# A change to a kernel

A Trainium2 kernel in raw Bass. Each change is traced through the code before it is run; then its result is given, and at the end why.

## The inputs

From the reference program:

~~~python
D_MODEL = 1024
BATCH = 1
SEQ = 256
DEPTH = 1
ATTN_HEADS = 8
HEAD_DIM = 64
ATTN_W = ATTN_HEADS * HEAD_DIM
MOBA_BLOCK = 256
MOBA_TOPK = 3
Q_CHUNK = 64
POOL_GROUPS = 4
POOL_GROUP_W = 128
POOL_W = POOL_GROUPS * POOL_GROUP_W
POOL_WINDOWS = (2, 4, 8, 16)
NUM_BUCKETS = 32
MAX_DISTANCE = 128
D_FF = 2816
CONV_W = 3
EPS = 1e-6
IN_W = 3 * ATTN_W + POOL_W + 2 * D_MODEL
DEPTH_2 = 2
N_MIXERS = 2
A_Q_HEADS = D_MODEL // HEAD_DIM
A_KV_HEADS = A_Q_HEADS // 4
A_GROUP = A_Q_HEADS // A_KV_HEADS
WINDOW = 128
B_HEADS = D_MODEL // HEAD_DIM
BLOCK = 128
REL_BUCKETS = 32
REL_MAX_DIST = 128
FORGET_BIAS_INIT = 2.0
N_A_LAYERS = (DEPTH_2 + 1) // 2
N_B_LAYERS = DEPTH_2 // 2
A_IN = (A_Q_HEADS + 2 * A_KV_HEADS) * HEAD_DIM
B_IN = 3 * B_HEADS * HEAD_DIM + B_HEADS
_drawn_inputs = setup_inputs
def setup_inputs(seed=0):
    out = dict(first_inputs(seed))
    for name, value in second_inputs(seed + 1).items():
        if name != "x":
            out[name + "_2"] = value
    return out
def setup_inputs(seed=0):
    import zlib
    import numpy as np
    out = dict(_drawn_inputs(seed))
    spreads = {}
    factors = {'ada_b': 3.575,
     'norm1_g': 8.0,
     'q_norm_g': 8.0,
     'k_norm_g': 8.0,
     'rel_bias': 8.0,
     'pool_scale': 8.0,
     'w_branch_attn': 6.409,
     'norm2_g': 8.0,
     'conv_b': 8.0,
     'norm_g_2': 7.436,
     'swa_q_g_2': 8.0,
     'swa_k_g_2': 8.0,
     'swa_sink_2': 64.0,
     'fox_b_f_2': 28.769,
     'fox_q_g_2': 8.0,
     'fox_k_g_2': 8.0}
    for name, (base, spread) in spreads.items():
        noise = np.random.default_rng([zlib.crc32(name.encode()), seed]).standard_normal(out[name].shape)
        drawn = base * np.exp(spread * noise) if base else spread * noise
        out[name] = __import__('jax').numpy.asarray(drawn.astype(out[name].dtype))
    for name, factor in factors.items():
        out[name] = (out[name] * factor).astype(out[name].dtype)
    return out
~~~

## The kernel

This version passes the check below. Parts that the changes do not touch are left out, as marked.

~~~python
from contextlib import ExitStack
import numpy as np
import concourse.bass as bass
from concourse import mybir
F32 = mybir.dt.float32
F32R = mybir.dt.float32r
ALU = mybir.AluOpType
ACT = mybir.ActivationFunctionType
P = 128
D = 1024
T = 256
KD = D // P
FF = 2816
HD = 64
UNIT = 2048
CW = 256
NS = 5
FIT = FF // CW
# ... lines 19 to 21 left out
KINDS = ["moba", "conv", "ffn", "swa", "ffn", "ffn", "fox", "ffn"]
NST = len(KINDS)
# ... lines 24 to 27 left out
HEADS = {"moba": 8, "swa": 16, "fox": 16}
HEAD0 = [sum(HEADS.get(k, 0) for k in KINDS[:s]) for s in range(NST)]
QK_UNITS = {"moba": [0, 1, 2, 3]}
QK0 = [sum(len(QK_UNITS.get(k, [])) for k in KINDS[:s]) for s in range(NST)]
V_UNITS = {"moba": [4, 5]}
OUT_UNITS = {"moba": 20, "swa": 6, "fox": 12}
BLOCKS = {"swa": [2, 0, 1], "fox": [2, 0, 4, 3, 1, 5]}
NORMED = {"swa": [(0, 0), (1, 0), (0, 1), (1, 1), (2, 0), (2, 1)],
          "fox": [(0, 0), (1, 0), (0, 1), (1, 1), (3, 0), (3, 1), (4, 0), (4, 1)]}
VALUES = {"swa": [(0, 0), (0, 1)], "fox": [(2, 0), (2, 1), (5, 0), (5, 1)]}
# ... lines 38 to 41 left out
ROWS_FROM = {"swa": 12, "fox": 16}
ROWS_STEP = {"swa": 2, "fox": 7}
# ... lines 44 to 46 left out
PIECES = 4
CHUNKS_IN = [6, 6, 9, 3, 9, 9, 0, 2]
FFN_ORDER = ([(0, 0), (0, 1), (1, 0), (1, 1), (0, 2)]
             + [u for j in range(2, FIT - 2) for u in ((j, 0), (j, 1), (j - 1, 2))]
             + [(FIT - 2, 0), (FIT - 2, 1), (FIT - 1, 0), (FIT - 1, 1), (FIT - 3, 2), (FIT - 2, 2), (FIT - 1, 2)])
PIECES_AT, SUMS_AT, COLS_AT, GATES_AT = {}, {}, {}, {}
for s0, kind0 in enumerate(KINDS):
    w0, n0 = W0[s0], CHUNKS_IN[s0]
    if kind0 in ("conv", "ffn"):
# ... lines 56 to 69 stand in the diff
        COLS_AT.update({w0 + u: 1 for u in (11, 13, 15, 18, 20, 23)})
# ... lines 71 to 79 stand in the diff
K_IDENT, K_HEADS, K_TRI, K_MASK, K_DUP, K_INV, K_END = 0, 128, 256, 384, 640, 896, 960
WINDOWS = (2, 4, 8, 16)
# ... lines 82 to 88 left out
def build(nc, a, consts, buckets, out):
    ctx = ExitStack()
    with ctx:
# ... lines 92 to 96 left out
        lo_base = nc.sbuf_base
        lo = sb("lo", [P, NS, UNIT], F32R)
        raw = nc.alloc_sbuf_tensor_at("raw", [P, NS, UNIT], F32, offset=lo_base)
# ... lines 100 to 102 left out
        h_hi = sb("h_hi", [P, KD, T], F32R)
        h_lo = sb("h_lo", [P, KD, T], F32R)
        QT = sb("QT", [P, 8, T])
        KT = sb("KT", [P, 8, T])
# ... lines 107 to 117 stand in the diff
        ones = sb("ones", [P, P])
        f_w = sb("f_w", [P, KD, 16])
        f_hi = sb("f_hi", [P, KD, 16], F32R)
        f_lo = sb("f_lo", [P, KD, 16], F32R)
# ... lines 122 to 134 left out
        banks = [ctx.enter_context(nc.psum_tensor(f"bank{b}", [P, 512], F32)) for b in range(8)]
        A, G, M, S = banks[0:4], banks[4:6], banks[6], banks[7]
# ... lines 137 to 148 left out
        pool_w = KT[:, 4:6, :].rearrange("p a (b c) -> p (a b) c", b=2)
        rows = TB[:, 0:2, :].rearrange("p a (b c) -> p (a b) c", b=2)
# ... lines 151 to 157 stand in the diff
        pro = [by_rows(raw[:, n, :]) for n in range(1, 5)] + [
            by_rows(V[:, :, :].rearrange("p a b -> p (a b)")), by_rows(QT[:, :, :].rearrange("p a b -> p (a b)")),
            by_rows(TB[:, 8:16, :].rearrange("p a b -> p (a b)")), ada[:, :, :, :].rearrange("p a b c -> p (a b) c")]
# ... lines 161 to 167 stand in the diff
        rows_full, small_full, x_full = sem("rows_full"), sem("small_full"), sem("x_full")
        c_full, c_turned = sem("c_full"), sem("c_turned")
        rows_clear = sem("rows_clear")
        bias_out, bias_in = sem("bias_out"), sem("bias_in")
        forget_out, stored = sem("forget_out"), sem("stored")
# ... lines 173 to 198 left out
        lf_ready, cum_done, nft_ready = sem("lf_ready"), sem("cum_done"), sem("nft_ready")
        rows_ones = sem("rows_ones")
# ... lines 201 to 203 left out
        ohi_done, olo_done = sem("ohi_done"), sem("olo_done")
# ... lines 205 to 325 left out
        def _(pool):
# ... lines 327 to 333 left out
            over_partitions = lambda ap: bass.AP(tensor=ap.tensor, offset=ap.offset, ap=[[0, P], [1, 16]])
# ... lines 335 to 337 left out
            def by_distance(n, heads):
                src = bass.AP(tensor=scratch.tensor, offset=scratch.offset + n * 16 * 384,
                              ap=[[1, P], [384, heads], [1, T]])
                pool.dma_start(TB[:, 0:heads, :], src).then_inc(bias_in, 16)
            next_piece = 0
            def load_pieces(stages):
                nonlocal next_piece
                last = PIECES * sum(CHUNKS_IN[:stages])
                while next_piece < last:
# ... lines 347 to 352 left out
                    pool.dma_start(ada[:, n % 2, :, :], ada_columns(c)[:, 2 * q:2 * q + 2, :]).then_inc(ada_full[n % 2], 16)
# ... lines 354 to 368 stand in the diff
                pool.dma_start(scratch[n, 0:heads, :], table_rows[0:heads, n, :]).then_inc(bias_out, 16)
# ... lines 370 to 376 left out
            forget_rows()
            load_pieces(NST)
        @block.scalar
        def _(act):
            next_hi = 0
            def split_to(w):
                nonlocal next_hi
                while next_hi <= w and next_hi < W0[-1]:
                    n = next_hi
                    act.wait_ge(raw_full[n % NS], 16 * loads_to(n))
                    nc.scalar.activation(hi[:, n % NS, :], raw[:, n % NS, :], ACT.Copy).then_inc(hi_ready, 1)
                    next_hi += 1
                    if n - 1 in GATES_AT and KINDS[GATES_AT[n - 1][0]] in ("conv", "ffn"):
                        gate_copy(*GATES_AT[n - 1])
            def split_through(s, u):
                split_to(W0[s] + u)
# ... lines 393 to 413 left out
            def modulated(b, t):
                act.wait_ge(acol_ready, 2 * b + 2)
                for h in range(2):
# ... lines 417 to 420 left out
                    for i in range(4):
                        k = 4 * h + i
                        ins = nc.scalar.activation(hf[:, k, :], A[2 * t + h][:, P * i:P * (i + 1)], ACT.Identity,
                                                   bias=modc[:, b, k:k + 1], scale=acol[:, b, k:k + 1])
                    ins.then_inc(hf_ready, 1)
            def boundary(b):
# ... lines 427 to 430 left out
                split_to(W0[b] + 2)
                norm_stats(b, 1)
                split_to(W0[b] + 3)
# ... lines 434 to 440 left out
            def conv_step(s, j):
                gate_u, value_u = order_of(s, j, 0), order_of(s, j, 1)
# ... lines 443 to 448 left out
                    act.wait_ge(cmul_done, j)
# ... lines 450 to 456 stand in the diff
                convolve_last(2)
                convolve_last(3)
                split_to(value_u + 3 if j < FIT - 1 else W0[s + 1] + 1)
            def ffn_step(s, j):
                f = PLAIN_NO[s]
                last_up = order_of(s, j, 1)
                split_to(last_up + 1)
                for t in range(2):
                    if t == 0:
                        act.wait_ge(gu_done, FIT * f + j + 1)
# ... lines 467 to 472 stand in the diff
                                     ACT.Copy).then_inc(hid_hi_done, 1)
                split_to(last_up + 3 if j < FIT - 1 else W0[s + 1] + 1)
# ... lines 475 to 481 left out
            def q_std(s, q):
# ... lines 483 to 485 left out
                nc.scalar.activation(hstd[:, q % 2, :], A[1][:, 0:8], ACT.Sqrt, bias=eps[:, 0:1],
# ... lines 487 to 513 left out
            def block_root(s, e):
                act.wait_ge(bsum_done, N0[s] + e + 1)
                n = normed_heads(s, NORMED[KINDS[s]][e][0])
                nc.scalar.activation(hstd[:, e % 2, 0:n], hstd[:, e % 2, 0:n], ACT.Sqrt, bias=eps[:, 0:1],
                                     scale=1.0 / HD).then_inc(bstd_ready, 1)
# ... lines 519 to 523 left out
            def block_values(s, v):
# ... lines 525 to 527 left out
                src, dst = ((product_bank(s, b, t)[:, CW:2 * CW], V[:, t, 0:CW]) if kind == "swa" else
                            (product_bank(s, b, t)[:, :], V[:, t, 512 * (v // 2):512 * (v // 2 + 1)]))
                nc.scalar.activation(dst, src, ACT.Copy).then_inc(v_ready, 1)
            def exps(s, h):
                n = HEAD0[s] + h
# ... lines 533 to 537 left out
                if KINDS[s] == "swa":
                    ins = nc.scalar.activation(st[:, 6:8], st[:, 2:4], ACT.Exp, bias=sink[:, h:h + 1])
                ins.then_inc(exp_done, 1)
            def pt_copy(s, h):
                n = HEAD0[s] + h
# ... lines 543 to 546 left out
                if KINDS[s] != "fox":
# ... lines 548 to 550 left out
            def out_hi(s, pair):
                n = HEAD0[s] // 2 + pair
                act.wait_ge(pv_done, 2 * n + 2)
# ... lines 554 to 565 stand in the diff
            r128 = lambda ap: ap.rearrange("(r c) -> r c", c=P)
            for tile, first, src in [
# ... lines 568 to 598 left out
            for s, kind in enumerate(KINDS):
# ... lines 600 to 608 left out
                elif kind == "moba":
# ... lines 610 to 631 left out
                    for r in range(8):
# ... lines 633 to 640 left out
                        if r == 5:
                            for g in range(4):
                                act.wait_ge(pw_done, g // 2 * 2 + 2)
                                nc.scalar.activation(sq[:, g, :], A[g // 2][:, T * (g % 2):T * (g % 2 + 1)], ACT.Copy,
# ... lines 645 to 648 left out
                elif kind == "swa":
                    gate_copy(s, 0)
                    block_square(s, 0)
                    block_root(s, 0)
                    block_values(s, 0)
                    block_square(s, 1)
                    block_root(s, 1)
# ... lines 656 to 658 left out
                    block_root(s, 2)
# ... lines 660 to 664 left out
                    block_root(s, 3)
# ... lines 666 to 668 left out
                    split_through(s, 6)
                    for t in range(HEADS[kind] + 3):
# ... lines 671 to 685 stand in the diff
                else:
                    gate_copy(s, 0)
                    block_square(s, 0)
                    block_root(s, 0)
                    block_square(s, 1)
                    block_root(s, 1)
# ... lines 692 to 694 left out
                    block_root(s, 2)
# ... lines 696 to 703 left out
                    block_root(s, 3)
# ... lines 705 to 710 left out
                    split_through(s, 8)
                    for t in range(HEADS[kind] + 3):
                        attention_step(s, t)
                        if 3 <= t < 7:
                            block_evict(s, t + 1)
                        if 1 <= t < 5:
                            block_square(s, t + 3)
                            block_root(s, t + 3)
                        if t in (5, 6):
                            block_values(s, t - 3)
                        if t in (0, 1):
                            split_through(s, 9 + t)
                        elif t in (3, 5, 7, 8, 9, 11):
                            split_through(s, 11 + (3, 5, 7, 8, 9, 11).index(t))
                        elif t == 17:
# ... lines 726 to 728 left out
        def _(dve):
# ... lines 730 to 733 left out
            def ada_op(c, k, src):
# ... lines 735 to 737 left out
                if k == 0:
                    if c >= 2:
                        dve.wait_ge(ada_used, c - 1)
                    nc.vector.tensor_scalar(acc, src, c_act[:, col:col + 1], None, ALU.mult).then_inc(ada_step, 1)
                else:
                    dve.wait_ge(ada_step, before + k)
                    nc.vector.scalar_tensor_tensor(acc, in0=src, scalar=c_act[:, col:col + 1], in1=acc,
                                                   op0=ALU.mult, op1=ALU.add).then_inc(ada_step, 1)
# ... lines 746 to 754 left out
            def columns(count):
                nonlocal next_mod
                for _ in range(count):
                    c = next_mod
                    s, part, half = chunk_of(c)
                    n = 8 * part + 4 * half
                    bias = C_ADAB + 24 * s if s < 2 else C_ADAB2[(s - 2) // 3] + 24 * ((s - 2) % 3)
                    dve.wait_ge(ada_used, c + 1)
                    nc.vector.tensor_tensor(modc[:, s, n:n + 4], M[:, 0:4], cols[:, bias + n:bias + n + 4],
                                            ALU.add).then_inc(mod_ready, 1)
                    if part == 1:
                        gain = (C_N1, C_N2)[s] if s < 2 else C_NG2 + 8 * (s - 2)
                        dve.wait_ge(mod_ready, c + 1)
                        nc.vector.scalar_tensor_tensor(acol[:, s, 4 * half:4 * half + 4], in0=modc[:, s, n:n + 4],
                                                       scalar=1.0, in1=cols[:, gain + 4 * half:gain + 4 * half + 4],
                                                       op0=ALU.add, op1=ALU.mult).then_inc(acol_ready, 1)
                    next_mod += 1
            def split_to(w):
                nonlocal next_lo
                while next_lo <= w and next_lo < W0[-1]:
                    n = next_lo
                    dve.wait_ge(hi_ready, n + 1)
                    nc.vector.tensor_tensor(lo[:, n % NS, :], raw[:, n % NS, :],
                                            hi[:, n % NS, :].bitcast(F32), ALU.subtract).then_inc(lo_ready, 1)
                    next_lo += 1
                    pieces(PIECES_AT.get(n, 0))
                    columns(COLS_AT.get(n, 0))
            def split_through(s, u):
                split_to(W0[s] + u)
            def residual(s, t):
                by = 0.5 if s >= 2 and KINDS[s] == "ffn" else 1.0
                dve.wait_ge(gate_ready, 2 * s + 2)
                for h in range(2):
# ... lines 788 to 792 left out
                    nc.vector.scalar_tensor_tensor(y[:, h, :], in0=A[2 * t + h][:, :], scalar=by,
                                                   in1=gate[:, 512 * h:512 * (h + 1)],
                                                   op0=ALU.mult, op1=ALU.mult).then_inc(y_ready, 1)
# ... lines 796 to 801 left out
            def split_h(b, t):
                for h in range(2):
# ... lines 804 to 808 left out
                    nc.vector.tensor_tensor(h_lo[:, dst[0], dst[1]], hf[:, dst[0], :],
                                            h_hi[:, dst[0], dst[1]].bitcast(F32), ALU.subtract).then_inc(h_ready, 1)
            def boundary(b):
                residual(b - 1, 0)
                root(b, 0)
                split_to(W0[b] + 1)
                split_h(b, 0)
                residual(b - 1, 1)
                split_to(W0[b] + 2)
                root(b, 1)
                split_to(W0[b] + 3)
                split_h(b, 1)
            def conv_step(s, j):
                def taps(q0):
                    dve.wait_ge(cv_ready, 4 * j + q0 + 2)
                    for back, c0, ready in ((1, C_CONVW[1], tap_done), (2, C_CONVW[0], conv_done)):
                        for q in (q0, q0 + 1):
# ... lines 826 to 829 left out
                            nc.vector.scalar_tensor_tensor(cv[:, q, back:T], in0=u[:, 0:T - back],
                                                           scalar=cols[:, c0 + tile:c0 + tile + 1],
                                                           in1=cv[:, q, back:T], op0=ALU.mult, op1=ALU.add
# ... lines 833 to 839 stand in the diff
                nc.vector.tensor_tensor(prod, sil[:, j % 2, :, :], cv[:, 2:4, :], ALU.mult).then_inc(cmul_done, 1)
                dve.wait_ge(cmul_done, j + 1)
                nc.vector.tensor_copy(hid_hi[:, j % 3, :, :], prod).then_inc(hid_hi_done, 1)
                dve.wait_ge(hid_hi_done, hid_count(s, j))
                nc.vector.tensor_tensor(hid_lo[:, j % 3, :, :], prod, hid_hi[:, j % 3, :, :].bitcast(F32),
                                        ALU.subtract).then_inc(hid_ready, 1)
                split_to(last_up + 3 if j < FIT - 1 else W0[s + 1])
            def mul(s, j, t):
                n = 2 * (FIT * PLAIN_NO[s] + j) + t + 1
                dve.wait_ge(silu_ready, n)
                nc.vector.tensor_tensor(prod[:, t, :], sil[:, 0, t, :], gu_bank(j, t)[:, CW:2 * CW],
                                        ALU.mult).then_inc(mul_done, 1)
            def ffn_step(s, j):
# ... lines 853 to 858 stand in the diff
                nc.vector.tensor_tensor(hid_lo[:, j % 3, :, :].rearrange("p a b -> p (a b)"), S[:, :],
                                        hid_hi[:, j % 3, :, :].rearrange("p a b -> p (a b)").bitcast(F32),
                                        ALU.subtract).then_inc(hid_ready, 1)
                split_to(last_up + 3 if j < FIT - 1 else W0[s + 1])
# ... lines 863 to 866 left out
            def q_norm(s, u):
# ... lines 868 to 870 left out
                is_q, n = {"moba": (u < 2, u % 2), "swa": (u >= 2, u - 2 if u >= 2 else 0),
                           "fox": (u % 2 == 0, u // 2)}[kind]
                gain = C_GAIN + {"moba": 0, "swa": 2, "fox": 4}[kind] + (0 if is_q else 1)
# ... lines 874 to 876 left out
                if is_q and kind != "fox":
                    dst = dst[:, :, ::-1]
                nc.vector.scalar_tensor_tensor(dst, in0=split4(bank_of(s, u)[:, :]), scalar=cols[:, gain:gain + 1],
                                               in1=split4(std[:, q % 2, :]), op0=ALU.mult, op1=ALU.mult).then_inc(qk_ready, 1)
# ... lines 881 to 885 left out
            def block_norm(s, e):
# ... lines 887 to 894 left out
                if n == 8:
                    src, dst = (ap.rearrange("p (a b) -> p a b", b=HD) for ap in (src, dst))
                    nc.vector.tensor_tensor(dst, src, by.unsqueeze(2).to_broadcast([P, 8, HD]), ALU.mult).then_inc(bn_ready, 1)
                else:
# ... lines 899 to 901 left out
                    nc.vector.tensor_tensor(dst.rearrange("p (a c b) -> p a c b", a=4, c=2), src, by,
                                            ALU.mult).then_inc(bn_ready, 1)
            def max_of(s, h):
# ... lines 905 to 908 left out
                most = nsink[:, h:h + 1] if kind == "swa" else -LOWEST
# ... lines 910 to 915 left out
            def normalise(s, h):
                n = HEAD0[s] + h
                st, pr = stat[:, n % 3, :], P_of[n % 3]
                dve.wait_ge(exp_done, n + 1)
                if KINDS[s] == "swa":
                    nc.vector.tensor_tensor(st[:, 4:6], st[:, 4:6], st[:, 6:8], ALU.add).then_inc(den_ready, 1)
                    dve.wait_ge(den_ready, HEAD0[s] + 2 * h + 1)
                nc.vector.reciprocal(st[:, 4:6], st[:, 4:6]).then_inc(den_ready, 1)
                dve.wait_ge(den_ready, n + 1 + (h + 1 if KINDS[s] == "swa" else 16 if KINDS[s] == "fox" else 0))
                nc.vector.tensor_scalar(pr[:, 0:P], pr[:, 0:P], st[:, 4:5], None, ALU.mult)
                nc.vector.tensor_scalar(pr[:, P:384], pr[:, P:384], st[:, 5:6], None, ALU.mult).then_inc(nm_done, 1)
            def out_lo(s, pair):
                n = HEAD0[s] // 2 + pair
                dve.wait_ge(ohi_done, n + 1)
                nc.vector.tensor_tensor(o_lo[:, pair, :], value_bank(2 * pair), o_hi[:, pair, :].bitcast(F32),
                                        ALU.subtract).then_inc(olo_done, 1)
            def attention_step(s, t):
                kind = KINDS[s]
                nh = HEADS[kind]
                if t < nh:
# ... lines 936 to 943 stand in the diff
                nonlocal pool_steps
# ... lines 945 to 947 left out
            def pool_branch(g):
# ... lines 949 to 958 left out
                step(nc.vector.tensor_tensor(mean, have[:, 0:16], kon[:, K_INV + 16 * g:K_INV + 16 * (g + 1)], ALU.mult))
                dst = std[:, g // 2, T * (g % 2):T * (g % 2 + 1)]
                nc.vector.tensor_tensor(dst[:, 0:16], mean, src[:, 0:16], ALU.subtract)
                nc.vector.scalar_tensor_tensor(dst[:, 16:T], in0=have[:, 16:T], scalar=1.0 / w, in1=src[:, 16:T],
                                               op0=ALU.mult, op1=ALU.subtract).then_inc(pool_ready, 1)
            def merge(half, splits):
# ... lines 965 to 972 left out
                for n in pair:
                    nc.vector.tensor_tensor(ma(n), A[n % 2][:, :], flat(TB[:, 8 + 2 * n:10 + 2 * n, :]),
                                            ALU.mult).then_inc(merge_a, 1)
                split_through(0, splits)
                dve.wait_ge(unit_done, base + 18 + 2 * half)
                for n in pair:
                    gate_p = (QT if n < 2 else KT)[:, 4 + 2 * (n % 2):6 + 2 * (n % 2), :]
                    nc.vector.tensor_tensor(mb(n), A[2 + n % 2][:, :], flat(gate_p), ALU.mult).then_inc(merge_b, 1)
# ... lines 981 to 986 left out
                for n in pair:
                    dve.wait_ge(merge_hi, n + 1)
                    nc.vector.tensor_tensor(flat(h_lo[:, 2 * n:2 * n + 2, :]), ma(n),
                                            flat(h_hi[:, 2 * n:2 * n + 2, :]).bitcast(F32), ALU.subtract).then_inc(merged, 1)
# ... lines 991 to 1006 left out
            nc.vector.tensor_scalar(cols[:, C_GAIN:C_GAIN + 6:2], cols[:, C_GAIN:C_GAIN + 6:2], HD ** -0.5, None,
                                    ALU.mult).then_inc(cols_done, 1)
            columns(4)
            split_to(0)
            split_h(0, 0)
            split_h(0, 1)
            split_to(1)
            for s, kind in enumerate(KINDS):
# ... lines 1015 to 1017 left out
                if kind == "conv":
                    for j in range(FIT):
                        conv_step(s, j)
                elif kind == "ffn":
                    for j in range(FIT):
                        ffn_step(s, j)
                elif kind == "moba":
                    dve.wait_ge(f_hi_done, 1)
                    nc.vector.tensor_tensor(f_lo[:, :, :], f_w[:, :, :], f_hi[:, :, :].bitcast(F32), ALU.subtract).then_inc(f_lo_done, 1)
# ... lines 1027 to 1029 left out
                        if u:
                            q_norm(s, u - 1)
# ... lines 1032 to 1038 stand in the diff
                        if t == 3:
                            split_through(s, 7)
# ... lines 1041 to 1043 left out
                    for r in range(8):
# ... lines 1045 to 1047 left out
                        if r == 6:
# ... lines 1049 to 1054 left out
                            nc.vector.tensor_tensor(pl, pm, ph.bitcast(F32), ALU.subtract).then_inc(pool_split, 1)
# ... lines 1056 to 1060 left out
                    split_to(W0[s + 1])
                elif kind == "swa":
                    nc.vector.tensor_scalar(nsink[:, :], sink[:, :], -1.0, None, ALU.mult)
# ... lines 1064 to 1070 left out
                    split_through(s, 5)
                    block_sums(s, 3)
# ... lines 1073 to 1085 stand in the diff
                    block_norm(s, 0)
                    block_sums(s, 1)
# ... lines 1088 to 1093 left out
                    nc.vector.tensor_tensor(fz[:, 0, :], A[0][:, 0:32], fb[:, :, :].rearrange("p a b -> p (a b)"),
                                            ALU.add).then_inc(fz_ready, 1)
                    dve.wait_ge(fz_ready, 1)
                    nc.vector.scalar_tensor_tensor(fz[:, 1, :], in0=fz[:, 0, :], scalar=-1.0, in1=fz[:, 0, :],
                                                   op0=ALU.mult, op1=ALU.min).then_inc(fz_ready, 1)
                    dve.wait_ge(f_ln, 1)
                    nc.vector.scalar_tensor_tensor(fz[:, 4, :], in0=fz[:, 0, :], scalar=0.0, in1=fz[:, 3, :],
                                                   op0=ALU.min, op1=ALU.subtract).then_inc(lf_ready, 1)
                    block_sums(s, 3)
# ... lines 1103 to 1112 stand in the diff
                            block_norm(s, t + 2)
                        if t in (0, 1, 3, 4, 6, 8, 9, 10, 12):
                            split_through(s, 8 + (0, 1, 3, 4, 6, 8, 9, 10, 12).index(t))
                    split_to(W0[s + 1])
# ... lines 1117 to 1119 left out
        def _(pe):
# ... lines 1121 to 1130 left out
            def take(w):
                if w in GATES_AT:
                    gate_rows(*GATES_AT[w])
                sums(SUMS_AT.get(w, 0))
# ... lines 1135 to 1167 left out
            def sums(count):
                nonlocal reduced
                for _ in range(count):
                    c = reduced
                    pe.wait_ge(ada_step, 8 * (c + 1 if c < PRO_DVE else c + 1 - PRO_CHUNKS + PRO_DVE))
                    if c:
                        pe.wait_ge(mod_ready, c)
                    if turned:
                        pe.wait_ge(gate_ready, turned)
                    for i in range(4):
                        ins = mm(M[:, i:i + 1], ada_sum[:, c % 2, P * i:P * (i + 1)], ones[:, 0:1], start=True, stop=True)
                    ins.then_inc(ada_used, 1)
                    reduced += 1
# ... lines 1181 to 1216 left out
            def last_downs(s):
                last = FIT - 1
                down(s, last - 1, 0)
                down(s, last, 0)
                down(s, last - 2, 1).then_inc(unit_done, 1)
                down(s, last - 1, 1).then_inc(unit_done, 1)
                if s < NST - 1:
                    turn_x(s + 1, 0)
                down(s, last, 1).then_inc(unit_done, 1)
# ... lines 1226 to 1240 left out
            def turn_hidden(s, j):
                for t in range(2):
                    pe.wait_ge(mul_done, 2 * (FIT * PLAIN_NO[s] + j) + t + 1)
# ... lines 1244 to 1319 left out
            def block_rows(s, b, t, first, last):
                kind = KINDS[s]
                bank = product_bank(s, b, t)
                for k in range(first, last):
                    w = W0[s] + 2 * b + k // 4
                    if k % 4 == 0:
                        if t == 0:
                            take(w)
                        pe.wait_ge(h_ready, 4 * s + 2 * t + k // 4 + 1)
                    if k == 0 and b >= 2:
                        r = 2 * (b - 2) + t
                        before = (t, 0) if b == 2 else (2 + (r - 3) // 2, (r - 3) % 2)
                        if r == 2:
                            pe.wait_ge(mod_ready, reduced)
                            pe.wait_ge(gate_ready, turned)
                        elif before in NORMED[kind]:
                            pe.wait_ge(bn_ready, N0[s] + NORMED[kind].index(before) + 1)
                        if r != 2 and before in VALUES[kind]:
                            pe.wait_ge(v_ready, V0[s] + VALUES[kind].index(before) + 1)
                    wh, wl = unit_of(w, 4)
                    xk_hi, xk_lo = h_hi[:, k, P * t:P * (t + 1)], h_lo[:, k, P * t:P * (t + 1)]
                    mm(bank[:, :], xk_hi, wh[:, k % 4, :], start=k == 0, stop=False, skip_group_check=True)
                    mm(bank[:, :], xk_hi, wl[:, k % 4, :], start=False, stop=False, skip_group_check=True)
                    ins = mm(bank[:, :], xk_lo, wh[:, k % 4, :], start=False, stop=k == KD - 1, skip_group_check=True)
                    if t and k % 4 == 3:
                        ins.then_inc(unit_done, 1)
                    elif k == KD - 1:
                        ins.then_inc(prod_done, 1)
            def turn_block(s, e):
                pe.wait_ge(bn_ready, N0[s] + e + 1)
                if e:
                    pe.wait_ge(bk_ready, N0[s] + e)
                for i in range(4):
                    ins = nc.tensor.transpose(S[:, P * i:P * (i + 1)], std[:, e % 2, P * i:P * (i + 1)], ident)
                ins.then_inc(bt_done, 1)
            def step_rows(s, t):
                kind = KINDS[s]
                first = ROWS_FROM[kind] + ROWS_STEP[kind] * t
                for r in range(first, min(first + ROWS_STEP[kind], 2 * KD * (len(BLOCKS[kind]) - 2))):
                    n = r // KD
                    block_rows(s, 2 + n // 2, n % 2, r % KD, r % KD + 1)
            def logits(s, h):
# ... lines 1362 to 1367 stand in the diff
                    pe.wait_ge(v_ready, V0[s] + 3 + h - SWITCH)
                L, row = logit_bank(h), HD * (h % 2)
                q = QT[row:row + HD, h // 2, :]
                k = (KT[row:row + HD, 4 + h // 4, :] if KINDS[s] == "swa" else KT[row:row + HD, h // 2, :])
                if KINDS[s] != "fox":
# ... lines 1373 to 1379 stand in the diff
                mm(L[:, P:384], f_q[:, P:T], f_k, start=False, stop=True, skip_group_check=True).then_inc(qk_done, 1)
            def turn(s, h):
                n = HEAD0[s] + h
# ... lines 1383 to 1388 left out
            def values(s, h):
                kind = KINDS[s]
                n = HEAD0[s] + h
                pair = n // 2
                pe.wait_ge(ptc_done, n + 1)
                if h % 2 == 0 and pair >= 1:
                    pe.wait_ge(olo_done, pair)
                if kind == "moba" and h % 4 == 0:
                    pe.wait_ge(v_ready, V0[s] + h // 4 + 1)
                elif h == 0:
                    pe.wait_ge(v_ready, V0[s] + 2)
                if h == SWITCH:
                    pe.wait_ge(mod_ready, reduced)
                    pe.wait_ge(gate_ready, turned)
                v = h // 4 if kind == "swa" else h
                row = HD * (h % 2)
                Z, pt = value_bank(h), PT_of[n % 2]
                mm(Z[row:row + HD, 0:T], V[:, 0, HD * v:HD * (v + 1)], pt[:, 0:T], start=True, stop=False,
                   skip_group_check=True)
                mm(Z[row:row + HD, P:T], V[:, 1, HD * v:HD * (v + 1)], pt[:, T:384], start=False, stop=True,
                   skip_group_check=True).then_inc(pv_done, 1)
            def attention_step(s, t):
                nh = HEADS[KINDS[s]]
                if t == 0:
                    logits(s, 0)
                if t + 1 < nh:
# ... lines 1415 to 1420 stand in the diff
                if t == 0:
                    take(w)
                pe.wait_ge(olo_done, HEAD0[s] // 2 + max(2 * o + 2, SWITCH // 2 if t else 0))
                if o == 0:
                    pe.wait_ge(am_done, HEAD0[s] + SWITCH)
# ... lines 1426 to 1428 left out
            def steps(s, turns):
                kind = KINDS[s]
                for t in range(HEADS[kind] + 3):
                    if t == 0:
                        step_rows(s, 0)
                        pe.wait_ge(bk_ready, N0[s] + 4)
                    attention_step(s, t)
                    if t in turns:
                        turn_block(s, 4 + turns.index(t))
                    if t:
                        step_rows(s, t)
                    if t == 10:
                        step_out(s, 0, 0)
                    elif t == 13:
                        step_out(s, 1, 0)
                    elif t == 14:
# ... lines 1445 to 1453 stand in the diff
                step_out(s, 3, 1)
            def q_unit(s, u):
# ... lines 1456 to 1459 left out
                if kind == "swa" and u == 5:
# ... lines 1461 to 1468 left out
            def out_units(s, xh, xl):
                first = W0[s] + OUT_UNITS[KINDS[s]]
                for o, t in [(0, 0), (0, 1), (1, 0), (2, 0), (3, 0), (1, 1), (2, 1), (3, 1)]:
                    if t == 0:
                        take(first + o)
                    elif o == 3:
# ... lines 1475 to 1510 left out
            for s, kind in enumerate(KINDS):
# ... lines 1512 to 1514 left out
                elif kind == "conv":
                    conv(s)
                elif kind == "moba":
# ... lines 1518 to 1522 left out
                    for t in range(HEADS[kind] + 3):
# ... lines 1524 to 1526 left out
                        if t < 6:
# ... lines 1528 to 1530 left out
                            else:
                                if t == 2:
                                    pe.wait_ge(v_ready, V0[s] + 1)
# ... lines 1534 to 1541 stand in the diff
                        else:
                            pe.wait_ge(sig_ready, r - 1)
                        half(base + 8 + r, G[r % 2], 0)
                        half(base + 8 + r, G[r % 2], 1)
                        if r == 5:
                            pe.wait_ge(pool_ready, 4)
                            for g in range(4):
                                mm(A[g // 2][:, T * (g % 2):T * (g % 2 + 1)], pool_w[:, g, :],
                                   std[:, g // 2, T * (g % 2):T * (g % 2 + 1)], start=True, stop=True).then_inc(pw_done, 1)
                    pe.wait_ge(pool_split, 1)
                    for m in range(4):
# ... lines 1553 to 1558 left out
                        for n in range(4):
                            for k in range(4):
                                ins = product(A[2 * (m % 2) + n // 2][:, T * (n % 2):T * (n % 2 + 1)],
# ... lines 1562 to 1566 left out
                else:
                    block_rows(s, 0, 0, 0, KD)
                    gate_rows(s, 0)
                    block_rows(s, 1, 0, 0, 4)
                    turn_x(s, 1)
# ... lines 1572 to 1588 stand in the diff
                        for k in range(KD):
                            ins = product(A[0][:, 16 * t:16 * (t + 1)], h_hi[:, k, P * t:P * (t + 1)],
# ... lines 1591 to 1598 stand in the diff
                    mm(A[1][0:16, P:T], lf[:, 0:16], ones[:, :], start=True, stop=False)
                    mm(A[1][0:16, P:T], lf[:, 16:32], tri, start=False, stop=True).then_inc(cum_done, 1)
                    block_rows(s, 2, 0, 0, KD)
                    turn_block(s, 2)
# ... lines 1603 to 1609 stand in the diff
    i, j = np.arange(P)[:, None], np.arange(P)[None, :]
# ... lines 1611 to 1619 left out
def bucket_tables():
    t = np.zeros((33, 2, 384), np.float32)
    for n, window in enumerate((T, P)):
        for x in range(384):
# ... lines 1624 to 1626 left out
            elif d < 16:
# ... lines 1628 to 1644 left out
~~~

## The check

Each version is built for the chip and then run in the instruction-level simulator with its race detector on. The run must end, and the outputs must be finite and agree with the reference within bounds. A version can fail by a data race, a semaphore race, a deadlock, NaN or inf, wrong values, a read of memory that it has not written, or a refusal by the build. The simulator fills memory that was never written with NaN and refuses most reads of bytes that still belong to an earlier tile.

## Change 1, to the kernel above

~~~diff
--- before.py
+++ after.py
@@ -56,14 +56,16 @@
         at = [3 + (p0 * 27 // (4 * n0) if n0 > 4 else p0) for p0 in range(4 * n0)]
         for u0 in at:
             PIECES_AT[w0 + u0] = PIECES_AT.get(w0 + u0, 0) + 1
-        due = [at[4 * c0 + 3] + 2 for c0 in range(n0)]
-        free = [u0 for u0 in range(at[7] + 5, 33) if not any(0 < u0 - u1 <= 2 for u1 in due)]
-        turns = (free[0], next(u0 for u0 in free if u0 >= free[0] + 2))
+        turns, at_sums = [], []
+        for u1 in (at[4 * c0 + 3] + 2 for c0 in range(n0)):
+            if len(at_sums) > 1 and len(turns) < 2 and u1 >= at_sums[-1] + 3:
+                turns.append(u1)
+                u1 += 2
+            at_sums.append(u1)
+            SUMS_AT[w0 + u1] = 1
+            COLS_AT[w0 + min(u1 + 1 + (u1 - 2 not in turns), 32)] = 1
+        turns += [at_sums[-1] + 3 + 3 * i0 for i0 in range(2)][len(turns):]
         GATES_AT[w0 + turns[0]], GATES_AT[w0 + turns[1]] = (s0, 0), (s0, 1)
-        for u1 in due:
-            u1 += 2 * (u1 in turns)
-            SUMS_AT[w0 + u1] = 1
-            COLS_AT[w0 + min(u1 + 2, 32)] = 1
     elif kind0 == "moba":
         PIECES_AT.update({w0 + u: 1 + (u in (8, 9, 10, 11, 13, 15, 16, 17, 18)) for u in range(4, 19)})
         SUMS_AT.update({w0 + u: 1 for u in (9, 11, 13, 16, 18, 21)})
@@ -71,9 +73,10 @@
         GATES_AT[w0 + 15], GATES_AT[w0 + 20] = (s0, 0), (s0, 1)
     elif kind0 == "swa":
         PIECES_AT[w0 + 4] = 2
-PIECES_STEP = {"moba": (), "swa": range(0, 8), "fox": ()}
-SUMS_STEP = {"moba": (), "swa": (1, 5, 9), "fox": ()}
-COLS_STEP = {"moba": (), "swa": (2, 6, 10), "fox": ()}
+PIECES_STEP = {"moba": (), "swa": range(8, 16), "fox": ()}
+SUMS_STEP = {"moba": (), "swa": (1,), "fox": ()}
+COLS_STEP = {"moba": (), "swa": (2,), "fox": ()}
+SUMS_LAST = {"swa": 2, "fox": 0}
 C_ADAB, C_N1, C_N2, C_NG2 = 0, 64, 72, 80
 C_ADAB2, C_CONVB, C_PSCALE, C_GAIN = (128, 256), 200, 244, 248
 C_CONVW = (328, 384, 428)
@@ -107,11 +110,15 @@
         V = sb("V", [P, 2, D])
         o_hi = sb("o_hi", [P, 8, T], F32R)
         o_lo = sb("o_lo", [P, 8, T], F32R)
+        tb_base = nc.sbuf_base
         TB = sb("TB", [P, 16, T])
+        f_rows = nc.alloc_sbuf_tensor_at("f_rows", [P, 16, T], F32R, offset=tb_base)
         sq = sb("sq", [P, 4, T])
         std = sb("std", [P, 2, 512])
         hstd = sb("hstd", [P, 2, 8])
+        tn_base = nc.sbuf_base
         tn = sb("tn", [P, 4, T])
+        f_parts = nc.alloc_sbuf_tensor_at("f_parts", [16, 4, T], F32R, offset=tn_base)
         work = sb("work", [P, 2048])
         cols = sb("cols", [P, 512])
         kon = sb("kon", [P, K_END])
@@ -151,7 +158,6 @@
         tables = tn[0:33, 0:3, :].rearrange("p a b -> p (a b)")
         table_rows = V[0:16, 0, 0:768].rearrange("p (a b) -> p a b", a=2)
         c_rows = std[0:16, 0, 0:P]
-        F_rows = tn[0:16, 2:4, :]
         hf = tn[:, :, :].rearrange("p a (b c) -> p (a b) c", b=2)
         squares = sq[:, :, :].rearrange("p (a b) c -> p a (b c)", a=2)
         by_rows = lambda ap: ap.rearrange("p (k n) -> p k n", k=4)
@@ -161,7 +167,7 @@
         def xn(t, h):
             return work[:, D * t + 512 * h:D * t + 512 * (h + 1)]
         scratch = nc.dram_tensor("bias_by_distance", (2, 16, 384), F32).ap()
-        scratch_f = nc.dram_tensor("forget_rows", (2, 16, T), F32).ap()
+        scratch_f = nc.dram_tensor("forget_rows", (4, 16, T), F32R).ap()
         raw_full = [sem(f"raw_full{n}") for n in range(NS)]
         pro_full = [sem(f"pro_full{n}") for n in range(8)]
         ada_full = [sem(f"ada_full{n}") for n in range(2)]
@@ -354,15 +360,15 @@
                     next_piece += 1
             def forget_rows():
                 pool.wait_ge(am_done, HEAD0[6])
-                nc.gpsimd.memset(TB[0:66, :, :], 1.0).then_inc(rows_ones, 1)
+                nc.gpsimd.memset(f_rows[0:68, :, :].bitcast(F32), 1.0).then_inc(rows_ones, 1)
                 pool.wait_ge(rows_ones, 1)
-                pool.wait_ge(nft_ready, 1)
-                pool.dma_start(scratch_f.rearrange("n h t -> h n t"), F_rows).then_inc(forget_out, 16)
+                pool.wait_ge(nft_ready, 4)
+                pool.dma_start(scratch_f.rearrange("n h t -> h n t"), f_parts[:, :, :]).then_inc(forget_out, 16)
                 pool.wait_ge(forget_out, 16)
                 for odd in range(2):
                     for n in range(2):
-                        pool.dma_start(TB[64 * odd + 1 - n:64 * odd + 2 - n, 8 - 8 * n:16 - 8 * n, :],
-                                       scratch_f[n:n + 1, odd:16:2, :]).then_inc(bias_in, 16)
+                        pool.dma_start(f_rows[64 * odd + 2 - 2 * n:64 * odd + 4 - 2 * n, 8 - 8 * n:16 - 8 * n, :],
+                                       scratch_f[2 * n:2 * n + 2, odd:16:2, :]).then_inc(bias_in, 16)
             pool.wait_ge(bias_rows, 1)
             for n in range(2):
                 heads = (8, 16)[n]
@@ -450,7 +456,7 @@
                 act.wait_ge(unit_done, gate_u + 1)
                 convolve_last(0)
                 convolve_last(1)
-                split_to(value_u + 1)
+                split_to(value_u + 2 if 0 < j < FIT - 2 else value_u + 1)
                 act.wait_ge(conv_done, 4 * j + 2)
                 nc.scalar.activation(sil[:, j % 2, :, :], cv[:, 0:2, :], ACT.Silu).then_inc(csilu_ready, 1)
                 act.wait_ge(unit_done, value_u + 1)
@@ -467,6 +473,8 @@
                     else:
                         act.wait_ge(unit_done, last_up + 1)
                     nc.scalar.activation(sil[:, 0, t, :], gu_bank(j, t)[:, 0:CW], ACT.Silu).then_inc(silu_ready, 1)
+                    if j == 0 and t == 0:
+                        split_to(last_up + 3)
                 split_to(last_up + 2)
                 act.wait_ge(hid_turned, FIT * f + j + 1)
                 nc.scalar.activation(hid_hi[:, j % 3, :, :].rearrange("p a b -> p (a b)"), S[:, :],
@@ -554,12 +562,12 @@
                 nc.scalar.activation(o_hi[:, pair, :], value_bank(2 * pair), ACT.Copy).then_inc(ohi_done, 1)
             def attention_step(s, t):
                 nh = HEADS[KINDS[s]]
+                if 0 <= t - 3 < nh and (t - 3) % 2:
+                    out_hi(s, (t - 3) // 2)
                 if t < nh:
                     exps(s, t)
                 if 0 <= t - 2 < nh:
                     pt_copy(s, t - 2)
-                if 0 <= t - 3 < nh and (t - 3) % 2:
-                    out_hi(s, (t - 3) // 2)
             act.wait_ge(c_turned, 1)
             nc.scalar.activation(c_act[:, :], S[:, 0:16], ACT.Silu).then_inc(c_done, 1)
             act.wait_ge(rows_clear, 1)
@@ -671,15 +679,14 @@
                         attention_step(s, t)
                         if t == 0:
                             block_root(s, 4)
-                        elif t == 1:
+                        elif t == 2:
                             block_evict(s, 4)
-                        elif t == 2:
                             block_square(s, 5)
                             block_root(s, 5)
-                        elif t == 4:
+                        elif t == 5:
                             block_evict(s, 5)
-                        elif t in (3, 5, 7, 9):
-                            split_through(s, 7 + (t - 3) // 2)
+                        if t in (1, 3, 5, 7):
+                            split_through(s, 7 + (t - 1) // 2)
                         elif t == 17:
                             split_through(s, 11)
                     split_through(s, NUNITS[kind] + 1)
@@ -833,7 +840,7 @@
                                                            ).then_inc(ready, 1)
                 last_up = order_of(s, j, 1)
                 taps(0)
-                split_to(last_up + 1)
+                split_to(last_up + 2 if 0 < j < FIT - 2 else last_up + 1)
                 taps(2)
                 dve.wait_ge(csilu_ready, j + 1)
                 dve.wait_ge(conv_done, 4 * j + 4)
@@ -853,6 +860,8 @@
                 last_up = order_of(s, j, 1)
                 split_to(last_up + 1)
                 mul(s, j, 0)
+                if j == 0:
+                    split_to(last_up + 3)
                 mul(s, j, 1)
                 split_to(last_up + 2)
                 dve.wait_ge(hid_hi_done, hid_count(s, j))
@@ -936,8 +945,8 @@
                     max_of(s, t)
                 if 0 <= t - 1 < nh:
                     normalise(s, t - 1)
-                if 0 <= t - 4 < nh and (t - 4) % 2:
-                    out_lo(s, (t - 4) // 2)
+                if 0 <= t - 3 < nh and (t - 3) % 2:
+                    out_lo(s, (t - 3) // 2)
                 columns(int(t in COLS_STEP[kind]))
                 pieces(int(t in PIECES_STEP[kind]))
             def step(ins):
@@ -1032,7 +1041,7 @@
                     split_through(s, 5)
                     q_norm(s, 3)
                     dve.wait_ge(bias_in, 16)
-                    for t in range(HEADS[kind] + 4):
+                    for t in range(HEADS[kind] + 3):
                         attention_step(s, t)
                         if t == 1:
                             split_through(s, 6)
@@ -1073,13 +1082,14 @@
                     block_norm(s, 3)
                     pieces(2)
                     dve.wait_ge(bias_in, 32)
-                    for t in range(HEADS[kind] + 4):
+                    for t in range(HEADS[kind] + 3):
                         attention_step(s, t)
                         if t in (0, 3):
                             block_sums(s, 4 + t // 3)
                             block_norm(s, 4 + t // 3)
-                        if t in (2, 4, 6, 8, 10):
-                            split_through(s, 6 + (t - 2) // 2)
+                        if t in (1, 2, 4, 6, 8):
+                            split_through(s, 6 + t // 2)
+                    columns(2)
                     split_to(W0[s + 1])
                 else:
                     block_sums(s, 0)
@@ -1103,10 +1113,17 @@
                     block_norm(s, 3)
                     split_through(s, 6)
                     dve.wait_ge(cum_done, 1)
-                    nc.vector.tensor_copy(F_rows[:, 0, :], A[1][0:16, 0:T])
-                    nc.vector.tensor_scalar(F_rows[:, 1, :], A[1][0:16, 0:T], -1.0, None, ALU.mult).then_inc(nft_ready, 1)
+                    nc.vector.tensor_copy(f_parts[:, 0, :], A[1][0:16, 0:T]).then_inc(nft_ready, 1)
+                    dve.wait_ge(nft_ready, 1)
+                    nc.vector.tensor_tensor(f_parts[:, 1, :], A[1][0:16, 0:T], f_parts[:, 0, :].bitcast(F32),
+                                            ALU.subtract).then_inc(nft_ready, 1)
+                    nc.vector.tensor_scalar(f_parts[:, 2, :], f_parts[:, 0, :].bitcast(F32), -1.0, None,
+                                            ALU.mult).then_inc(nft_ready, 1)
+                    dve.wait_ge(nft_ready, 2)
+                    nc.vector.tensor_scalar(f_parts[:, 3, :], f_parts[:, 1, :].bitcast(F32), -1.0, None,
+                                            ALU.mult).then_inc(nft_ready, 1)
                     split_through(s, 7)
-                    for t in range(HEADS[kind] + 4):
+                    for t in range(HEADS[kind] + 3):
                         attention_step(s, t)
                         if 2 <= t < 6:
                             block_sums(s, t + 2)
@@ -1362,6 +1379,8 @@
                 n = HEAD0[s] + h
                 if n >= 2:
                     pe.wait_ge(am_done, n - 1)
+                if h == 0 and KINDS[s] == "fox":
+                    pe.wait_ge(bias_in, 96)
                 if h == SWITCH:
                     pe.wait_ge(bk_ready, N0[s] + len(NORMED[KINDS[s]]))
                 if h in (SWITCH, SWITCH + 1) and KINDS[s] == "fox":
@@ -1373,7 +1392,7 @@
                     mm(L[:, 0:P], q[:, 0:P], k[:, 0:P], start=True, stop=True)
                     mm(L[:, P:384], q[:, P:T], k, start=True, stop=True).then_inc(qk_done, 1)
                     return
-                f_q, f_k = TB[row:row + 2, 8 + h // 2, :], TB[row:row + 2, h // 2, :]
+                f_q, f_k = f_rows[row:row + 4, 8 + h // 2, :], f_rows[row:row + 4, h // 2, :]
                 mm(L[:, 0:P], q[:, 0:P], k[:, 0:P], start=True, stop=False, skip_group_check=True)
                 mm(L[:, 0:P], f_q[:, 0:P], f_k[:, 0:P], start=False, stop=True, skip_group_check=True)
                 mm(L[:, P:384], q[:, P:T], k, start=False, stop=False, skip_group_check=True)
@@ -1415,6 +1434,8 @@
                     logits(s, t + 1)
                 if 0 <= t - 2 < nh:
                     turn(s, t - 2)
+                if 0 <= t - 3 < nh:
+                    values(s, t - 3)
                 sums(int(t in SUMS_STEP[KINDS[s]]))
             def step_out(s, o, t):
                 w = W0[s] + OUT_UNITS[KINDS[s]] + o
@@ -1445,9 +1466,12 @@
                         step_out(s, 0, 1)
                     elif t == 17:
                         step_out(s, 2, 0)
-                    if t >= 3:
-                        values(s, t - 3)
+                last = SUMS_LAST[kind]
+                if last:
+                    pe.wait_ge(olo_done, (HEAD0[s] + HEADS[kind]) // 2)
+                    sums(1)
                 step_out(s, 3, 0)
+                sums(last // 2)
                 step_out(s, 1, 1)
                 step_out(s, 2, 1)
                 turn_x(s + 1, 0)
@@ -1534,8 +1558,6 @@
                                 if t == 4:
                                     pe.wait_ge(v_ready, V0[s] + 2)
                                 half(base + u, G[u % 2], t % 2)
-                        if t >= 3:
-                            values(s, t - 3)
                     for r in range(8):
                         if r < 2:
                             pe.wait_ge(p_ready, r + 1)
@@ -1572,17 +1594,17 @@
                     block_rows(s, 1, 0, 4, KD)
                     gate_rows(s, 1)
                     block_rows(s, 0, 1, 0, KD)
-                    turn_block(s, 0)
                     if kind == "swa":
                         block_rows(s, 1, 1, 0, 4)
+                        turn_block(s, 0)
+                        block_rows(s, 1, 1, 4, KD)
                         turn_block(s, 1)
-                        block_rows(s, 1, 1, 4, KD)
-                        block_rows(s, 2, 0, 0, 4)
+                        block_rows(s, 2, 0, 0, 6)
                         turn_block(s, 2)
-                        block_rows(s, 2, 0, 4, KD)
+                        block_rows(s, 2, 0, 6, KD)
                         block_rows(s, 2, 1, 0, 4)
                         turn_block(s, 3)
-                        steps(s, (1, 4))
+                        steps(s, (2, 5))
                         continue
                     pe.wait_ge(f_lo_done, 1)
                     for t in range(2):
@@ -1591,8 +1613,9 @@
                                           h_lo[:, k, P * t:P * (t + 1)], f_hi[:, k, :], f_lo[:, k, :], k == 0, k == KD - 1)
                     ins.then_inc(fl_done, 1)
                     block_rows(s, 1, 1, 0, 4)
+                    turn_block(s, 0)
+                    block_rows(s, 1, 1, 4, KD)
                     turn_block(s, 1)
-                    block_rows(s, 1, 1, 4, KD)
                     pe.wait_ge(lf_ready, 1)
                     lf = fz[:, 4, :]
                     mm(A[1][0:16, 0:P], lf[:, 0:16], tri, start=True, stop=True)
@@ -1603,7 +1626,6 @@
                     block_rows(s, 2, 1, 0, 4)
                     turn_block(s, 3)
                     block_rows(s, 2, 1, 4, KD)
-                    pe.wait_ge(bias_in, 96)
                     steps(s, (3, 4, 5, 6))
 def constants():
     k = np.zeros((P, K_END), np.float32)
~~~

### Trace

1. Hunks in order.
   - Timetable for conv/ffn: `SUMS_AT`, `COLS_AT`, `GATES_AT`.
   - swa steps: pieces at 8..15, one sum at t=1, `SUMS_LAST` 2.
   - `f_rows` aliases TB and `f_parts` aliases tn, both F32R. `F_rows` is removed, and `scratch_f` becomes (4,16,T) F32R.
   - Pool `forget_rows`: memset of 68 partitions, `nft_ready` 4, two-row DMAs.
   - Scalar: conv and ffn splits earlier, `out_hi` before `exps`, swa evict/split steps moved.
   - Vector: conv and ffn splits earlier, `out_lo` at t-3, loops of HEADS+3, swa splits moved, `columns(2)` at the end, four `f_parts` ops.
   - PE: `bias_in` 96 moved into `logits`, K=4 rows, `values` moved into `attention_step`, late sums, `turn_block` positions moved.

2. Timetable, conv, n0=6. Due points are 8, 12, 17, 21, 26, 30.
   - The code gives sums at 8, 12, 19, 21, 28, 30, columns at 10, 14, 20, 23, 29, 32, and gates at 17 and 26.
   - The ffn with n0=9 gives sums 7, 10, 15, 16, 21, 22, 25, 28, 31, columns 9, 12, 16, 18, 22, 24, 27, 30, 32, and gates 13 and 19.
   - With n0=2, sums are 8 and 12, and gates are 15 and 18.
   - No key collides, so six, nine and two sums match `CHUNKS_IN`.

3. Do the gates find their modulation? Four columns come first, and each stage adds its `CHUNKS_IN`. Conv starts at 10 and needs 12; `len(at_sums) > 1` puts two sums before the gate, with columns at 10 and 14 before 17. Stage 4 starts at 28 and needs 30, with columns at 9 and 12 before 13. The last stage starts at 46 and needs 48, with columns at 10 and 14 before 15. All are met.

4. Can close sums cycle? In ffn, sum 16 waits `mod_ready` of the columns placed after lo 16. Those columns wait for the sum in `take(15)`, which PE issued earlier, and lo 16 comes first in `split_to`. Chunk 4's first piece is at 15 and needs `ada_used` of chunk 2, summed at `take(15)`, unit (5,1). Vector reaches lo 15 at the end of j=4, and that unit needs nothing from j=5. Chunk 6 at 21 against the sum at 21 has the same form. No cycle appears.

5. Conv early split: at j=6 Vector runs `split_to(20)` before `taps(2)`, and the columns there need `take(19)`, which is down(5). Of the hiddens, that needs only hidden 5, finished in the previous step. At j=4, columns 14 need `take(12)`; at j=7, columns 23 need `take(21)`. From j=2 on, unit 3j+2 reuses the slot of 3j-3, the value unit of j-1. Scalar's gate copies fall at splits 18 and 27, at the ends of steps 5 and 8, after its evictions. The j==0 ffn split reaches w0+4, in the slot of the previous stage's last unit, already consumed.

6. Attention pipeline, middle trip t. PE: `logits(t+1)` wants `max_of(t-1)`; `turn(t-2)` wants `normalise(t-2)`, Vector step t-1; `values(t-3)` wants `ptc_done` from Scalar step t-1. For even h it also wants `olo_done` of the earlier pair, now Vector step t-1. Scalar's `out_hi` at t wants `values(t-3)` at PE step t. Vector's `out_lo` at t wants Scalar's at t. Every edge points to an earlier step or to an earlier engine within the step. At t=nh+2, t-3=nh-1 is odd, so the last pair gets both halves, and HEADS+3 suffices. In moba, `values(0)` at t=3 wants `v_ready` V0+1, already awaited at t==2.

7. swa blocks: Vector runs sums/norm 4 at t=0 and 5 at t=3. PE turns 4 at t=2 and 5 at t=5, and Scalar evicts at 2 and 5. At t=2 Scalar's `block_root(s, 5)` waits for Vector step 3, which needs `logits(3)` from the start of PE step 2 and `exps(2)`, already issued. `logits(SWITCH)` needs all six evictions, so SWITCH must be at least 7. Its definition is left out, but fox has eight evictions with block 7 turned at PE step 6, so a passing fox already needs SWITCH of at least 8. The question closes through fox.

8. swa splits: Scalar gets 7, 8, 9, 10 at t=1, 3, 5, 7; Vector gets 6, 7, 8, 9, 10 at 1, 2, 4, 6, 8. Unit 10 reuses unit 5, done when `step_rows` ends r=15 at t=1. Unit 11 at t=17 needs out unit 0, done at t=14. Fine.

9. swa sums: pieces are 2+2+8=12, three chunks. The first chunk has four pieces before t=1. The chunk starting at t=12 needs `ada_used` of the first, done. Late sums write M after `olo_done` of every pair, so value reads are over. `columns(2)` follows Vector's loop, and the unit it might hold back, w0+10, is already split at t=8. The second sum waits `mod_ready` of the first. Columns total 28, as boundary 4 needs.

10. swa preamble: `block_rows(s, 2, 0, 0, 6)` now takes w0+5 before `turn_block(s, 2)`. Would Scalar evict block 2 before splitting unit 5? Those lines are left out. Vector splits 5 before `block_sums(s, 3)`, so Scalar must split 5 before its root 3; its place relative to evict 2 stays unseen. This is a residual risk.

11. Fox: `turn_block(s, 0)`, with its `bn_ready` wait, no longer precedes the products into A[0]. Could A[0] hold block (0,0)? By `before = (t, 0) if b == 2`, (2,0) and (2,1) share the banks of (0,0) and (1,0). The cumulative sum in A[1] is read by Vector while all of (2,1) may run, without an `nft_ready` wait in the printed lines, so that pair does not include A[1]. A rotation over G and M fits, though `product_bank` is unseen. Later turns keep `bn_ready` and `bk_ready` in order.

12. Forget rows: f_q is [1, 1, Fhi, Flo] and f_k is [-Fhi, -Flo, 1, 1]. The product is Fq-Fk with both residues. n=0 fills partitions 2-3, slots 8..15; n=1 fills partitions 0-1, slots 0..7; odd adds 64, top 68, equal to the memset. Shapes are [2,8,T] on both sides. `nft_ready` steps 1, 2, 3, 4, and waits 1 and 2 guard the reads of parts 0 and 1, as the Trainium skill asks for a same-engine read after write on VectorE. The DMA is on Pool, where a float32r destination is allowed.

13. `bias_in` is 2·16+4·16=96. The first K=4 read lies in `logits(s, 0)` behind that wait. The wait formerly also preceded `step_rows(s, 0)`, but r=2 there has its own `mod_ready` and `gate_ready` waits. `f_parts` now covers all of tn on 16 partitions; `hf` was consumed through `h_ready`, and its next write follows attention. TB is free by `am_done` HEAD0[6].

14. No printed line gives a failure. The riskiest new access is the K=4 read of `f_rows`, closed by `pe.wait_ge(bias_in, 96)`. Unseen eviction order in step 10 and the A[0] reuse in step 11 leave deadlock and a race as the alternatives. The forecast is a pass.

Verdict before the run: it passes the check (chance of passing: 73 in 100).

### Result

The version deadlocked.

~~~text
DeadlockException: Deadlock detected!
simulate(): machine quiescent with 22 timeline(s) still parked — deadlock:
  core 0 I-12708: parked on SemWait { wait: SyncWait { sync_type: semaphore, id: 199, ant_name: Some("ptc_done"), wait_mode: sem_ge_imm, wait_value: Some(27), wait_reg: None }, receive_overhead_ns: 29 }
  core 0 I-2403: parked on SemWait { wait: SyncWait { sync_type: semaphore, id: 179, ant_name: Some("bsum_done"), wait_mode: sem_ge_imm, wait_value: Some(13), wait_reg: None }, receive_overhead_ns: 8 }
[cut]
~~~

## Trying a fix

N0 of fox is 6 and HEAD0[6] is 24. So `bsum_done` 13 is Scalar's `block_root(s, 6)` at t=3, and `ptc_done` 27 is PE's `turn(s, 3)` at t=5; the other 20 parked timelines are cut. Vector runs `block_sums(s, 6)` at t=4, after `attention_step(s, 4)`. The change's `out_lo` at t-3 puts pair 0 there, waiting on `ohi_done` from Scalar's `out_hi` at t=4. Scalar, parked at t=3, never reaches it, nor `pt_copy(s, 2)`. Formerly pair 0's `out_lo` came at t=5. A repair can let Scalar issue that `out_hi` before waiting for those sums. Moving fox's squares and roots to Vector's step does so and keeps the early `out_lo`. In swa, root 5 meets Vector's t=3, which has no `out_lo`.

~~~diff
--- before.py
+++ after.py
@@ -721,7 +721,7 @@
                         if 3 <= t < 7:
                             block_evict(s, t + 1)
-                        if 1 <= t < 5:
-                            block_square(s, t + 3)
-                            block_root(s, t + 3)
+                        if 2 <= t < 6:
+                            block_square(s, t + 2)
+                            block_root(s, t + 2)
                         if t in (5, 6):
                             block_values(s, t - 3)
~~~

Blocks 4 to 7 are now squared, summed and rooted at t=2 to 5 on both engines, each after its own `attention_step`, so root 6 follows `out_hi` of pair 0. Vector's norms stay at t=2 to 5, ahead of the turns at 3 to 6. PE's rows for each block end a step before its square. The risk is a left-out wait in `block_square` or `block_evict`, or a race in fox that the deadlock hid. Chance of passing: 83 in 100.

The patched version passed the check.

The run confirms that moving the squares and roots to Vector's step ends the deadlock, though the patched version was not run on a chip. It cures the fault and keeps the early `out_lo`. It gives up Scalar's one-step lead for fox's squares as well as its roots. In swa, `block_root(s, 5)` at t=2 keeps the same lead, which is harmless while Vector's t=3 has no `out_lo`.

## Why change 1 failed

The deciding rule comes from the code and the message: an engine parked at a wait cannot reach its own later increment. The Trainium skill's page on PSUM makes the Scalar and Vector queues strict FIFO, and its page on hangs names unsatisfiable waits. A chip would therefore hang too (not run). Before the change, an `out_lo` at Vector step t needed the `out_hi` of Scalar step t-1, which Scalar issues before that step's root. So no fox block sum stood behind a wait that the parked Scalar had still to serve.

The trace in hindsight. Step 6 went wrong. It said "Every edge points to an earlier step or to an earlier engine within the step", which covers the attention calls alone. The block calls on the same two queues were not composed with them.

Step 7 found the dangerous form, a Scalar root at t=2 that waits for Vector step 3. In swa that is harmless. The step then used fox only to bound SWITCH and did not run fox's roots at t=1 to 4. Step 11 treated fox's turns and banks, not its roots.

Step 14's "No printed line gives a failure" is false: the body of `block_sums` is left out, but its call, the two waits and the order of the calls on both engines are printed, and they show the cycle. The doubts of steps 10 and 11 are not the fault reported, and the patched version passed without touching either.

To carry over. When a wait moves earlier on one engine, list every call on its partner engines that waits for an increment which now comes after that wait, and run the queues together for each stage kind, at the first step where the moved call actually fires.
